# A change to a kernel

A Trainium2 kernel in Tile. Each change is traced through the code before it is run; then its result is given, and at the end why.

## The inputs

From the reference program:

~~~python
D_MODEL = 2048
BATCH = 1
SEQ = 256
DEPTH = 1
N_MIXERS = 2
ATTN_HEAD_DIM = 64
ATTN_Q_HEADS = D_MODEL // ATTN_HEAD_DIM
ATTN_KV_HEADS = 8
ATTN_GROUP = ATTN_Q_HEADS // ATTN_KV_HEADS
WINDOW = 128
ATTN_BLOCK = 128
ROPE_THETA = 10000.0
ATTN_QKV_W = (ATTN_Q_HEADS + 2 * ATTN_KV_HEADS) * ATTN_HEAD_DIM
MLSTM_HEADS = 4
MLSTM_DV = D_MODEL // MLSTM_HEADS
MLSTM_DK = MLSTM_DV // 2
MLSTM_CHUNK = 64
MLSTM_QK_W = MLSTM_HEADS * MLSTM_DK
MLSTM_V_W = MLSTM_HEADS * MLSTM_DV
MLSTM_IN_W = 2 * MLSTM_QK_W + 2 * MLSTM_V_W + 4 * MLSTM_HEADS
D_FF = 4 * D_MODEL
DEEPNORM_ALPHA = (2.0 * DEPTH) ** 0.25
DEEPNORM_BETA = (8.0 * DEPTH) ** -0.25
LN_EPS = 1e-5
HEAD_NORM_EPS = 1e-6
kernel_name = 'hybrid_swa_sink_mlstm_deepnorm_adaln'
~~~

The reference program's inputs, by name, type and shape:

~~~text
x: float32 [1, 256, 2048]
c: float32 [1, 2048]
positions: int32 [1, 256]
attn_w_qkv: float32 [1, 2048, 3072]
attn_b_qkv: float32 [1, 3072]
attn_sink: float32 [1, 32]
attn_w_o: float32 [1, 2048, 2048]
attn_b_o: float32 [1, 2048]
mlstm_w_in: float32 [0, 2048, 6160]
mlstm_b_in: float32 [0, 6160]
mlstm_norm_w: float32 [0, 2048]
mlstm_w_o: float32 [0, 2048, 2048]
mlstm_b_o: float32 [0, 2048]
mod_w: float32 [1, 2048, 12288]
mod_b: float32 [1, 12288]
mlp_w1: float32 [1, 2048, 8192]
mlp_b1: float32 [1, 8192]
mlp_w2: float32 [1, 8192, 2048]
mlp_b2: float32 [1, 2048]
ln_mix_g: float32 [1, 2048]
ln_mix_b: float32 [1, 2048]
ln_mlp_g: float32 [1, 2048]
ln_mlp_b: float32 [1, 2048]
~~~

## The kernel

This version passes the check below. Parts that the changes do not touch are left out, as marked.

~~~python
import math
from contextlib import ExitStack
import numpy as np
import concourse.bass as bass
import concourse.tile as tile
from concourse import mybir
from concourse._compat import with_exitstack
from concourse.masks import make_identity
F32 = mybir.dt.float32
F32R = mybir.dt.float32r
I32 = mybir.dt.int32
AF = mybir.ActivationFunctionType
OP = mybir.AluOpType
AX = mybir.AxisListType
PSUM = bass.MemoryType.PSUM
D = 2048
S = 256
NT = S // 128
NK = D // 128
QKV = 3072
FF = 8192
DH = 64
NH = 32
ALPHA = 2.0 ** 0.25
# ... lines 25 to 34 stand in the diff
FFP = (0, 4, 4, 0)
GMP = 1
CORD = [4, 0, 5, 1, 2, 3]
UNITS = [(k, p) for k in range(NK) for p in range(3)]
RAWS = 5
MORE = 3
NHIGH = 5
NLOW = 5
VECS = 2
def mod_chunks():
    out = []
    for which, sizes, prods in (("m", MIXG, MIXP), ("f", FFG, FFP)):
        k0 = 0
        for nk, p in zip(sizes, prods):
            out += [("w" + which, p, k0, i) for i in range(2 * p)]
            out += [("c" + which, n, k, 0) for k in range(k0 + p, k0 + nk) for n in range(2)]
            k0 += nk
    for which, p in (("m", GMP), ("f", 0)):
        out += [("rg" + which, h, i, 0) for h in range(p) for i in range(8)]
# ... lines 54 to 59 stand in the diff
    nc = tc.nc
    cst = ctx.enter_context(tc.tile_pool(name="cst", bufs=1))
    sml = ctx.enter_context(tc.tile_pool(name="sml", bufs=4))
    raws = ctx.enter_context(tc.tile_pool(name="raws", bufs=RAWS))
    whp = ctx.enter_context(tc.tile_pool(name="whp", bufs=NHIGH))
    wlp = ctx.enter_context(tc.tile_pool(name="wlp", bufs=NLOW))
    gen = ctx.enter_context(tc.tile_pool(name="gen", bufs=20))
    psum = ctx.enter_context(tc.tile_pool(name="psum", bufs=8, space=PSUM))
    def bank(name="pa"):
        return psum.tile([128, 512], F32, name=name, tag="bank")
    dram = ctx.enter_context(tc.tile_pool(name="dram", bufs=1, space=bass.MemoryType.DRAM))
    early = ExitStack()
    ctx.push(early.__exit__)
    raws2 = early.enter_context(tc.tile_pool(name="raws2", bufs=MORE))
    more = []
    def g4b(dt=F32):
        if not more:
            early.close()
            more.append(ctx.enter_context(tc.tile_pool(name="gen2", bufs=2 * MORE)))
        return more[0].tile([128, 1024], dt, tag="g4b", name="g4b")
    def g4(dt=F32):
        return gen.tile([128, 1024], dt, tag="g4", name="g4")
    def f32(x):
        return x.bitcast(F32)
    cT = cst.tile([128, NK], F32, name="cT")
    nc.sync.dma_start(cT, a["cT"])
    pack = cst.tile([128, 274], F32, name="pack")
    nc.scalar.dma_start(pack, a["pack"])
    b1 = pack[:, NK:NK + 64]
# ... lines 89 to 91 left out
    ident = cst.tile([128, 128], F32, name="ident")
    make_identity(nc, ident)
    onesr = g4(F32R)[:, :128]
    nc.vector.memset(ones := g4()[:, :128], 1.0)
    nc.vector.tensor_copy(onesr, ones)
    eps = cst.tile([128, 1], F32, name="eps")
    nc.vector.memset(eps, LN_EPS)
    both = cst.tile([128, 2], F32, name="both")
    nc.gpsimd.memset(both, 0.0)
    for base in (0, -64):
        nc.gpsimd.affine_select(out=both, in_=both, compare_op=OP.not_equal, fill=1.0, base=base,
                                pattern=[[-32, 2]], channel_multiplier=1)
    nsnk = cst.tile([128, NH], F32, name="nsnk")
    nc.vector.tensor_scalar_mul(nsnk, snk, -1.0)
    cact = cst.tile([128, NK], F32, name="cact")
# ... lines 107 to 121 stand in the diff
        nc.gpsimd.affine_select(out=msk[:, 0, 128:], in_=msk[:, 0, 128:], compare_op=OP.is_ge, fill=NEG, base=0,
                                pattern=[[-1, 128]], channel_multiplier=1)
        nc.gpsimd.affine_select(out=msk[:, 1, :128], in_=msk[:, 1, :128], compare_op=OP.is_ge, fill=NEG, base=0,
                                pattern=[[1, 128]], channel_multiplier=-1)
        return msk
    trig = cst.tile([128, 2, 3, NT, 32], F32, name="trig")
    def rotary_tables():
        tmp = g4()
        posf = cst.tile([128, NT], F32, name="posf")
        nc.vector.tensor_copy(posf, posi)
        ang, kk, nang = (v.rearrange("p (t n) -> p t n", t=NT) for v in (tmp[:, :64], tmp[:, 64:128], tmp[:, 128:192]))
        for t in range(NT):
            nc.vector.tensor_scalar(ang[:, t], invf, posf[:, t:t + 1], None, op0=OP.mult)
        magic = 12582912.0
        c1 = 6.28125
        c2 = float((np.array(2 * math.pi - c1, np.float32).view(np.uint32) & np.uint32(0xFFFFF000)).view(np.float32))
        c3 = float(np.float32(2 * math.pi - c1 - c2))
        nc.vector.tensor_scalar(kk, ang, 1.0 / (2 * math.pi), magic, op0=OP.mult, op1=OP.add)
        nc.vector.tensor_scalar_add(kk, kk, -magic)
        yield
        for cc in (c1, c2, c3):
            nc.vector.scalar_tensor_tensor(ang, kk, -cc, ang, op0=OP.mult, op1=OP.add)
        pi = float(np.float32(3.1415925))
        nc.vector.tensor_scalar(ang, ang, pi, -pi, op0=OP.min, op1=OP.max)
        yield
        nc.vector.tensor_scalar_mul(nang, ang, -1.0)
        nc.vector.tensor_tensor(nang, nang, ang, op=OP.min)
        nc.vector.tensor_scalar_add(nang, nang, float(np.float32(math.pi / 2)))
        yield
        nc.scalar.activation(trig[:, 0, 2], ang, AF.Sin)
        nc.scalar.activation(trig[:, 0, 0], nang, AF.Sin)
        yield
        nc.vector.tensor_scalar_mul(trig[:, 0, 1], trig[:, 0, 2], -1.0)
        nc.vector.tensor_scalar_mul(trig[:, 1], trig[:, 0], DH ** -0.5)
        yield
    def bias_rows(src, n):
        m = n // 512
        raw, hl, one, sel = g4(), g4(F32R)[:, :512], g4(), g4(F32R)
        nc.gpsimd.memset(raw[:, :512], 0.0)
        nc.gpsimd.memset(one, 0.0)
        v = one[:, :m * 128].rearrange("p (m n) -> p m n", m=m)
        for p in (0, 32):
            nc.gpsimd.dma_start(raw[p:p + m, :512], src.rearrange("o (m n) -> (o m) n", m=m))
            nc.gpsimd.affine_select(out=v, in_=v, compare_op=OP.not_equal, fill=1.0, base=-p,
                                    pattern=[[-1, m], [0, 128]], channel_multiplier=1)
        def split():
            nc.vector.tensor_copy(hl, raw[:, :512])
            nc.vector.tensor_sub(hl[32:32 + m], raw[32:32 + m, :512], f32(hl[32:32 + m]))
            nc.scalar.copy(sel, one)
        def add(ps, c):
            nc.tensor.matmul(ps, sel[:, c * 128:c * 128 + 128], hl, start=False, stop=True)
        return split, add
    def bias_all(src, b):
# ... lines 175 to 180 stand in the diff
            self.hs, self.ls, self.src = [], [], []
            self.free, self.home, self.used = [raws] * RAWS + [raws2] * MORE, [], 0
            self.of = []
            self.deep = True
            self.at = self.im = 0
            self.nh, self.nl = NHIGH, NLOW
            self.stop = 0
            self.pace = VECS
            self.pin = self.behind = False
            self.prev = None
            self.side = {}
        def plan(self, src, use=None, kept=0):
            self.q.append((src, use, kept))
        def loads(self):
            while len(self.raw) < len(self.q) and self.free:
                if len(self.raw) in self.side:
                    self.side.pop(len(self.raw))()
                self.home.append(self.free.pop(0))
                r = self.home[-1].tile([128, 2048], F32, name="raw")
                nc.sync.dma_start(r, self.q[len(self.raw)][0])
                self.raw.append(r)
        def freed(self, n):
            if self.deep or self.home[n] is raws:
                self.free.append(self.home[n])
        def pinned(self, i):
            if self.pin:
                tc.keep_in_program_order(i)
        def low(self):
            n = len(self.ls)
            r, kept = self.src[n]
            l = (g4, g4b)[kept - 1](F32R) if kept else wlp.tile([128, 1024], F32R, name="wl")
            self.pinned(nc.vector.tensor_sub(l, r, f32(self.hs[n])))
            self.ls.append(l)
            if n % 2:
                self.freed(self.of[n])
        def pump(self, vecs, must=0):
            while len(self.ls) < must or self.at < len(self.q):
                self.loads()
                n = len(self.hs)
                if len(self.ls) < n - 1 and len(self.ls) - self.used < self.nl or len(self.ls) < min(must, n):
                    self.low()
                    continue
                if self.at >= len(self.q) or self.at == self.stop:
                    return
                assert self.at < len(self.raw)
                src, use, kept = self.q[self.at]
                if use is not None:
                    if not vecs and n >= must:
                        return
                    vecs = max(vecs - 1, 0)
                    use(self.raw[self.at])
                    self.at += 1
                    self.freed(self.at - 1)
                    continue
                if n >= must and (n - self.used >= self.nh or kept):
                    return
                h = (g4, g4b)[kept - 1](F32R) if kept else whp.tile([128, 1024], F32R, name="wh")
                s = self.raw[self.at][:, n % 2 * 1024:n % 2 * 1024 + 1024]
                self.pinned(nc.scalar.copy(h, s))
                self.hs.append(h)
# ... lines 241 to 268 stand in the diff
                self.loads()
                if self.q[self.at][1] is None:
                    break
                self.q[self.at][1](self.raw[self.at])
                self.at += 1
                self.freed(self.at - 1)
            self.loads()
    S = Stream()
    class Mod:
        def __init__(self, chunks, width):
            self.chunks = chunks
# ... lines 280 to 282 left out
            self.n = len(chunks)
            self.i = 0
            self.first = True
            self.at = None
        def plan(self, i):
            S.plan(a["mod"][self.chunks[i]], self.step)
        def quad(self, lhsT, rhs, stop):
            w = self.w
            for j in range(4):
                i = nc.tensor.matmul(self.ps[32 * j:32 * j + 32, :w], lhsT[j] if type(lhsT) is list else lhsT,
                                     rhs[j], start=self.first, stop=stop)
                if j == 0:
                    S.pinned(i)
                    if S.behind and S.prev is not None:
                        tc.add_manual_dep(i.ins, S.prev.name, ORDER_ONLY, reason="behind")
            self.first = False
        def step(self, raw):
            w, kc, i = self.w, self.kc, self.i
            if i == 0:
                self.ps = self.at() if self.at else bank("pm")
            r = raw.rearrange("p (k j n) -> p k j n", k=kc // 2 if self.pairs else kc, j=4)
            self.i += 1
            last = self.i == self.n
            for k in range(kc):
                kt = i * kc + k
                if self.pairs:
                    if k % 2 == 0:
                        cols = [cact[:, kt + j // 2:kt + j // 2 + 1].to_broadcast([128, 32]) for j in range(4)]
                        self.quad(cols, [r[:, k // 2, j] for j in range(4)], last and k == kc - 2)
# ... lines 312 to 322 stand in the diff
        def plan(self, i):
            S.plan(a["mod"][self.chunk], self.step)
        def step(self, raw):
            S.pinned(nc.vector.tensor_tensor_reduce(out=raw, in0=raw, in1=cb, scale=1.0, scalar=0.0,
                                                    op0=OP.mult, op1=OP.add, accum_out=self.dst))
    class Group:
        def __init__(self, which, k0, nk, p, mb, dst):
            self.k0, self.nk, self.p, self.mb, self.dst = k0, nk, p, mb, dst
            self.m = Mod([MODS["w" + which, p, k0, i] for i in range(2 * p)], 64 * p) if p else None
            rows = [(self.m, i) for i in range(2 * p)]
            cols = [(Col(MODS["c" + which, n, k, 0], dst[:, n, k:k + 1]), 0)
                    for k in range(k0 + p, k0 + nk) for n in range(2)]
            self.set(rows, cols)
        def set(self, rows, cols):
            self.todo = []
            while rows or cols:
                if rows:
                    self.todo.append(rows.pop(0))
                if cols:
                    self.todo.append(cols.pop(0))
            self.n, self.planned = len(self.todo), 0
        def plan(self, n=1):
            for _ in range(n):
                if self.planned < self.n:
                    m, i = self.todo[self.planned]
                    m.plan(i)
                    self.planned += 1
        def columns(self):
            p, k0 = self.p, self.k0
            if p < self.nk:
                d, b = (v[:, :, k0 + p:k0 + self.nk] for v in (self.dst, self.mb))
                nc.vector.tensor_tensor(d, d, b, op=OP.add)
# ... lines 355 to 361 stand in the diff
            elif p == 2:
                nc.tensor.transpose(pt[:, :128], r[:, :128], ident)
                v = pt[:, :128].rearrange("p (n k q) -> p n k q", n=2, k=2)[:, :, :, 0]
            else:
                for h in range(2):
                    nc.tensor.transpose(pt[:, h * 128:h * 128 + 128], r[:, h * 128:h * 128 + 128], ident)
                v = pt[:, :256].rearrange("p (h j q) -> p j h q", h=2, j=4)[:, :, :, 0]
                for n in range(2):
                    d, b = (u[:, n, k0:k0 + 4].rearrange("p (j h) -> p j h", j=2) for u in (self.dst, self.mb))
# ... lines 371 to 376 stand in the diff
            rows, cols, self.p, self.gb = [], [], p, gb
            self.ms = []
            for h in range(p):
                m = Mod([MODS["rg" + which, h, i, 0] for i in range(8)], 256)
                m.out = lambda m=m, h=h: self.rows(m, h)
                self.ms.append(m)
                rows += [(m, i) for i in range(8)]
            self.col = cst.tile([128, NK], F32, name="col" + which)
            cols = [(Col(MODS["cg" + which, 0, k, 0], self.col[:, k:k + 1]), 0)
                    for k in range(8 * p, NK)]
# ... lines 387 to 393 stand in the diff
            v = pt[:, :256].rearrange("p (x j q) -> p j x q", x=2, j=4)[:, :, :, 0]
            d = self.col[:, 8 * h:8 * h + 8].rearrange("p (j x) -> p j x", j=4)
            b = self.gb[:, 8 * h:8 * h + 8].rearrange("p (j x) -> p j x", j=4)
            nc.vector.tensor_tensor(d, v, b, op=OP.add)
        def spread(self, g):
            d, b = self.col[:, 8 * self.p:], self.gb[:, 8 * self.p:]
            nc.vector.tensor_tensor(d, d, b, op=OP.add)
            pt = bank("pt")
            nc.tensor.matmul(pt[:NK, :128], self.col, ident, start=True, stop=True)
            r = sml.tile([NK, 128], F32, name="grow", bufs=1)
            nc.scalar.copy(r, pt[:NK, :128])
            nc.gpsimd.dma_start(self.row.rearrange("o (k n) -> (o k) n", k=NK), r)
            for h in range(2):
                nc.gpsimd.dma_start(g[h], self.row[:, h * 1024:h * 1024 + 1024].partition_broadcast(128))
            return lambda c: g[c // 2][:, (c % 2) * 512:(c % 2) * 512 + 512]
    def groups(which, sizes, prods, mb, dst):
        out, k0 = [], 0
        for nk, p in zip(sizes, prods):
            out.append(Group(which, k0, nk, p, mb, dst))
            k0 += nk
        return out
    modm = cst.tile([128, 2, NK], F32, name="modm")
    modf = cst.tile([128, 2, NK], F32, name="modf")
    m_mix = groups("m", MIXG, MIXP, modmb, modm)
# ... lines 418 to 437 stand in the diff
        for _ in range(n):
            while lp[0] < len(late) and late[lp[0]].planned == late[lp[0]].n:
                lp[0] += 1
            if lp[0] < len(late):
                late[lp[0]].plan()
    OUTS = [(c, j) for j in range(4) for c in range(4)]
    for n in range(-PRE, OUT_AT + 16):
        plan_late(SLOT_FILL[n + PRE])
        if n == X_AT:
# ... lines 447 to 453 stand in the diff
    W1_FILL = [1, 1, 1, 0, 0, 2, 0, 3, 0, 0, 0, 0, 0, 0, 0, 0]
    W1A = [(kg, fq) for p in ((0, 1), (2, 3)) for q in ((0, 1), (2, 3)) for kg in p for fq in q]
    for n, (kg, fq) in enumerate(W1A):
        left = [m.n - m.planned for m in m_ff]
        for _ in range(max(W1_FILL[n], left[2] if n == 6 else 0, left[2] + left[3] if n == 8 else 0)):
            m_ff[2 if m_ff[2].planned < m_ff[2].n else 3].plan()
        S.plan(a["w1a"][kg, fq])
    NF = FF // 128 // BLK
    for blk in range(BLK):
        for f in range(NF):
            if blk:
                if blk == 1 and f % 2:
                    if f == 1:
                        first_gf = len(S.q)
                    m_gf.plan()
                S.plan(a["w1b"][(blk - 1) * NF + f])
        for c in range(4):
            for kg in range(4):
                if blk == 1 and kg % 2:
                    m_gf.plan()
                S.plan(a["w2"][blk, c, kg], None, max(kg - 1, 0) if blk == BLK - 1 and c == 3 else 0)
    acc, xts, held, xs = {}, {}, {}, []
# ... lines 476 to 505 stand in the diff
        if new:
            acc[c] = (g4b if late_tiles else g4)()
        for t in range(NT):
            bq(pss[t], c)
            add_part(pss[t], t, c, new)
    def banks():
        return [bank() for _ in range(NT)]
    sums = [banks() for _ in range(3)]
# ... lines 514 to 552 stand in the diff
            S.pinned(nc.scalar.copy(d, ps))
        else:
            S.pinned(nc.vector.tensor_add(d, d, ps))
    def qkv(g, p):
        hh, hl = held[g]
        wh, wl = S.main()
        c = CORD[p]
        pss = half.pop(c, None) or banks()
        for k2 in (0, 2):
# ... lines 562 to 568 stand in the diff
        if g < 3:
            half[c] = pss
        else:
            evict(c, pss)
    def run(gen, mid=()):
        next(gen)
        for f in mid:
            f()
        for _ in gen:
            pass
    def idle(n):
        ps = bank()
        for _ in range(n):
            tc.keep_in_program_order(nc.tensor.matmul(
                ps, onesr, onesr[:, None, :].to_broadcast([128, 4, 128]), start=True, stop=True))
# ... lines 584 to 623 stand in the diff
        A, B = acc[c], (g4b if late_tiles else g4)()
        Av = A.rearrange("p (t h d) -> p t h d", t=NT, h=8)
        Bv = B.rearrange("p (t h d) -> p t h d", t=NT, h=8)
        def tab(n):
            return trig[:, which, n, :, None, :].to_broadcast([128, NT, 8, 32])
        halves = [slice(0, 32), slice(32, 64)]
        for x in range(2):
            nc.vector.tensor_tensor(Bv[:, :, :, halves[x]], Av[:, :, :, halves[1 - x]], tab(1 + x), op=OP.mult)
        yield A
        for x in range(2):
            nc.vector.tensor_tensor(Av[:, :, :, halves[x]], Av[:, :, :, halves[x]], tab(0), op=OP.mult)
        yield A
        nc.vector.tensor_add(A, A, B)
        yield A
    def whole(gen):
        for A in gen:
            pass
        return A
    def heads_T(A):
        out = g4()
        for pr in range(2):
            pt = bank("pt")
            for i in range(2):
                for t in range(NT):
                    c = t * 512 + (pr * 2 + i) * 128
                    nc.tensor.transpose(pt[:, i * 256 + t * 128:i * 256 + t * 128 + 128], A[:, c:c + 128], ident)
            nc.scalar.copy(out[:, pr * 512:pr * 512 + 512], pt)
        return out
    qA, qT, PS, PP, PT, oT, ys = {}, {}, {}, {}, {}, {}, {}
    def scores(n):
        j, t, rp = n // 4, n // 2 % 2, n % 2
        hs = slice((2 * j + rp) * 4, (2 * j + rp) * 4 + 4)
        pss = [bank() for _ in range(2)]
# ... lines 657 to 674 left out
        for i in range(2):
            for s in range(2):
                r = 2 * s + i
                nc.scalar.activation(P[:, r * 256:r * 256 + 256], P[:, r * 256:r * 256 + 256], AF.Exp, scale=-1.0,
                                     bias=nm[:, r:r + 1], accum_out=sm[:, r:r + 1])
# ... lines 680 to 693 left out
    def probs_T(n):
        P = PP.pop(n)
        pT = g4()
        for kt in range(NT):
            pt = bank("pt")
# ... lines 699 to 721 left out
        nc.vector.tensor_tensor(tmp, ps, gt(c), op=OP.mult)
# ... lines 723 to 738 left out
    sc = []
# ... lines 740 to 750 left out
    def project(c, j):
        pss = [bank() for _ in range(NT)]
        last = j == 3 and c == 3
        wh, wl = S.main()
# ... lines 755 to 781 left out
        for t, ps in enumerate(pss):
# ... lines 783 to 789 left out
            if j == 3:
                z = part(xs, t, c)
                nc.vector.tensor_mul(y, y, g1(c))
                nc.vector.scalar_tensor_tensor(z, z, ALPHA, y, op0=OP.mult, op1=OP.add)
                nc.vector.bn_stats(st[t][:, c], z)
    def project_0(c):
        for t in range(NT):
            y, z = part(ys, t, c), part(xs, t, c)
            nc.vector.tensor_mul(y, y, g1(c))
            nc.vector.scalar_tensor_tensor(z, z, ALPHA, y, op0=OP.mult, op1=OP.add)
    a2 = cst.tile([128, NK], F32, name="a2")
    b2 = cst.tile([128, NK], F32, name="b2")
    def ff_columns(g):
        m_ff[g].columns()
        s = slice(4 * g, 4 * g + 4)
        scf, shf = modf[:, 0], modf[:, 1]
        nc.vector.tensor_mul(a2[:, s], lnT[:, 0, s], scf[:, s])
        nc.vector.tensor_mul(b2[:, s], lnT[:, 1, s], scf[:, s])
        nc.vector.tensor_add(b2[:, s], b2[:, s], shf[:, s])
    S.nh, S.nl = NHIGH, NLOW
    kA = whole(rope(4, 0))
    run(qkv(*LATE[0]))
    qA[0] = whole(rope(0, 1))
# ... lines 813 to 820 stand in the diff
            out.append(lambda: probs_T(n - 1))
        if n < 16:
            out.append(lambda: normalise(n))
        return out
    todo = []
    S.behind = True
    for n in range(OUT_AT + 16):
        j, i = n // 4, n % 4
        if n < 16:
            scores(n)
        for f in todo:
            f()
        todo = []
# ... lines 834 to 842 stand in the diff
        mid = mids(n)
        if j < 3:
            if i == 2:
                turn = rope(j + 1, 1)
                mid += [lambda: next(turn), lambda: next(turn)]
            if i == 3:
                mid.append(lambda: qA.__setitem__(j + 1, next(turn)))
                mid.append(lambda: qT.__setitem__(j + 1, heads_T(qA[j + 1])))
        next(w, None)
        for f in mid:
            f()
        next(w, None)
        if 0 < n <= 16 and n % 2 == 0:
            todo.append(values(n - 1))
        if n == 13:
            g1 = m_gm.spread([g4(), g4()])
            st = [sml.tile([128, 4, 6], F32, name=f"st{t}", bufs=2) for t in range(NT)]
# ... lines 860 to 863 left out
    def ff_input(g):
        both, hf = [g4(F32R), g4(F32R)], g4()
        for kp in range(2):
            pt = bank("pt")
# ... lines 868 to 872 left out
            for i in range(2):
                k = 4 * g + 2 * kp + i
                s = slice((2 * kp + i) * 256, (2 * kp + i) * 256 + 256)
                hh, hl = (both[kp][:, i * 512 + x * 256:i * 512 + x * 256 + 256] for x in range(2))
                nc.scalar.activation(hh, pt[:, i * 256:i * 256 + 256], AF.Identity,
                                     scale=a2[:, k:k + 1], bias=b2[:, k:k + 1])
                if i:
                    nc.scalar.activation(hf[:, s], pt[:, i * 256:i * 256 + 256], AF.Identity,
                                         scale=a2[:, k:k + 1], bias=b2[:, k:k + 1])
# ... lines 882 to 915 left out
    for n, (kg, fq) in enumerate(W1A):
# ... lines 917 to 919 left out
        wh, wl = S.main()
        for fp in range(2):
# ... lines 922 to 924 left out
            for fi in range(2):
                o = ps[:, fi * 256:fi * 256 + 256]
                for k in range(4):
                    w = (fp * 2 + fi) * 4 + k
                    hb = ff_in(4 * kg + k)
                    hh, hl = hb[:, :256], hb[:, 256:]
                    new, end = kg % 2 == 0 and fi + k == 0, kg % 2 == 1 and fi == 1 and k == 3
# ... lines 932 to 943 left out
    def ff_hidden(blk):
        nonlocal g2
        us = []
        for f in range(NF):
# ... lines 948 to 950 left out
            wh, wl = S.main()
# ... lines 952 to 962 left out
    def ff_mm(ps, us, kg, t, w, start, stop, ks=range(4)):
        wh, wl = w
# ... lines 965 to 969 left out
    def ff_out(blk, us, c):
        pss = [bank() for _ in range(NT)]
# ... lines 972 to 980 left out
    S.stop = first_gf
# ... lines 982 to 999 left out
        S.stop = 0
# ... lines 1001 to 1013 left out
    for c in range(3):
        pss = ff_out(blk, us, c)
        base(c + 1)
        for t, ps in enumerate(pss):
# ... lines 1018 to 1020 left out
        ps = bank()
# ... lines 1022 to 1036 left out
def _layout(i):
# ... lines 1038 to 1040 left out
    mw, mb = f(i["mod_w"])[0], f(i["mod_b"])[0]
# ... lines 1042 to 1048 left out
    def chunk(kind, p, k, j):
        which = kind[-1]
        sc, sh, g = (sc_m, sh_m, g_m) if which == "m" else (sc_f, sh_f, g_f)
# ... lines 1052 to 1067 left out
    turned = np.arange(QKV)
    turned[:D] = turned[:D].reshape(4, 2, 4, DH).transpose(0, 2, 1, 3).reshape(D)
    wq = f(i["attn_w_qkv"])[0][:, turned].reshape(NK, 128, 6, 512)[:, :, CORD]
# ... lines 1071 to 1108 left out
~~~

## The check

Each version is built for the chip and then run in the instruction-level simulator with its race detector on. The run must end, and the outputs must be finite and agree with the reference within bounds. A version can fail by a data race, a semaphore race, a deadlock, NaN or inf, wrong values, a read of memory that it has not written, or a refusal by the build. The simulator fills memory that was never written with NaN and refuses most reads of bytes that still belong to an earlier tile. Tile gives a tile its slot at its first write; tiles of one tag take their slots in the order in which the code first writes them, while other ready work may be reordered; a deadlock over slots is found when the kernel is built. The race detector takes semaphore waits and drains, with what follows from them, as order. Queue order serves between TensorE's matmuls and transposes, except in the row-tile case below; on another engine it does not order a compute instruction's write after an earlier compute instruction's read, whatever the distance. It also counts as data races, when nothing orders them, two engines on one PSUM bank and 32-partition quadrant, reads included; two matmuls from different row tiles of one tiling mode into one bank and quadrant; and two Pool instructions in which different Q7 cores both read or both write the same 16 partitions, the cores being counted from each operand's start partition. A wait on an engine's compute instruction covers its earlier compute instructions. Most reads of SBUF or PSUM bytes last written under another tensor's name are refused, padding included.

## Change 1, to the kernel above

~~~diff
--- before.py
+++ after.py
@@ -25,10 +25,10 @@
 LN_EPS = 1e-5
 NEG = -1.0e30
 BLK = 4
-PRE = 4
+PRE = 2
 OUT_AT = 5
-X_AT = 15
-SLOT_FILL = (1, 1, 1, 1, 2, 1, 2, 2, 1, 2, 2, 1, 2, 2, 1, 2, 2, 1, 2, 2, 1, 2, 0, 0, 0)
+X_AT = 12
+SLOT_FILL = (1, 1, 2, 2, 2, 2, 3, 2, 1, 2, 2, 1, 2, 2, 1, 2, 2, 1, 2, 1, 0, 0, 0)
 MIXG = (1,) * 16
 MIXP = tuple(int(k < 4 or k % 2) for k in range(16))
 FFG = (4, 4, 4, 4)
@@ -54,6 +54,94 @@
         out += [("cg" + which, 0, k, 0) for k in range(8 * p, NK)]
     return {c: i for i, c in enumerate(out)}
 MODS = mod_chunks()
+SEQ = [(0, [1, 2]), (1, [3]), (2, []), ((0, 3), [4]), ((0, 4), [5]), (3, [6]), (4, [7]), (5, []),
+       ((1, 3), [8]), ((1, 4), [9]), (6, [10]), (7, [11]), (8, []), ((2, 3), [12]), ((2, 4), [13]),
+       (9, [14]), (10, [15]), (11, [])]
+XK = {0: 2, 2: 2, 4: 4, 8: 4, 12: 4}
+def first_loads():
+    out = [("m", 0, 0), ("m", 0, 1)]
+    for n, ks in SEQ:
+        out.append(("w", n))
+        out += [("m", k, i) for k in ks for i in range(2)]
+    return out
+def first_order():
+    cost = dict(gP=1.1, gD=2.37, r=.27, c=.3, a=.16, H=.55, T=.42, S=.42, h=1.0, l=1.18, u=1.37, e=.6, sp=.85, cp=.6)
+    ops = {}
+    def op(key, eng, after, rank, kind=None):
+        ops[key] = eng, cost[kind or key[0]], after, rank
+    for k in range(NK):
+        g0, g1 = ("g", k, 0), ("g", k, 1)
+        if MIXP[k]:
+            op(g0, "PE", [("m", k, 0)], 0, "gP")
+            op(g1, "PE", [("m", k, 1), g0], 0, "gP")
+            op(("r", k), "ACT", [g1], 0)
+            op(("c", k), "PE", [("r", k)], 0)
+            op(("a", k), "DVE", [("c", k)], 0)
+        else:
+            for i, g in enumerate((g0, g1)):
+                op(g, "DVE", [("m", k, i), ("cp", 3)], 2, "gD")
+            op(("a", k), "DVE", [g0, g1], 0)
+        op(("H", k), "ACT", [("a", k)], 0)
+        op(("T", k), "DVE", [("a", k)], 1)
+        op(("S", k), "DVE", [("H", k), ("T", k)], 0)
+    halves, last, freed = [], {"e": [("cp", 3)]}, []
+    for n, _ in SEQ:
+        q = type(n) is tuple
+        for x in range(2):
+            h, l = ("h", n, x), ("l", n, x)
+            op(h, "ACT", [("w", n)] + [("h",) + v for v in halves[-1:]], 1)
+            op(l, "DVE", [h] + [("l",) + v for v in halves[-1:]], 1)
+            if len(halves) >= NHIGH:
+                ops[h][2].append(freed[len(halves) - NHIGH])
+            if len(halves) >= NLOW:
+                ops[l][2].append(freed[len(halves) - NLOW])
+            halves.append((n, x))
+            freed.append(("u", n, 2 + x if q else 2 * x + 1))
+        for i in range(4):
+            ks = range(4 * n[0], 4 * n[0] + 4) if q else [UNITS[4 * n + i][0]]
+            after = [("l", n, i % 2 if q else i // 2)] + [("S", k) for k in ks] + last.get(q, [])
+            if q and i % 2 == 0:
+                after += last.get("e", [])
+            op(("u", n, i), "PE", after, 3)
+            last[q] = [("u", n, i)]
+            if q and i % 2:
+                op(("e", n, i // 2), "DVE" if n[0] else "ACT", [("u", n, i)], 1)
+                last["e"] = [("e", n, i // 2)]
+    for i in range(4):
+        op(("sp", i), "PE", [("cp", i - 1)] if i else [("u", SEQ[0][0], 1)], 4)
+        op(("cp", i), "ACT", [("sp", i)], 0)
+    loads = first_loads()
+    frees = {("g",) + v[1:] if v[0] == "m" else ("l", v[1], 1) for v in loads}
+    land, done, engine, slots, out, at = {}, {}, dict(PE=0.0, ACT=0.0, DVE=0.0), [0.0] * (RAWS + MORE), [], 4.6
+    ranks = {k: i for i, k in enumerate(ops)}
+    while ops:
+        while len(land) < len(loads) and slots:
+            v = loads[len(land)]
+            d = 2.47 * (1 + XK.get(v[1], 0) / 4 * (v[0] == "m" and v[2] == 0 and v[1] > 0))
+            at = max(at, slots.pop(0) + 2.6) + d
+            land[v] = at + .1
+        best = None
+        for key, (eng, d, after, rank) in ops.items():
+            t = engine[eng]
+            for x in after:
+                if x in done:
+                    e, end = done[x]
+                    t = max(t, end + (0 if e == eng else .35 if e == "PE" else .15))
+                elif x in land:
+                    t = max(t, land[x])
+                else:
+                    break
+            else:
+                if best is None or (round(t, 2), rank, ranks[key]) < best[0]:
+                    best = (round(t, 2), rank, ranks[key]), key, t
+        _, key, t = best
+        eng, d, _, _ = ops.pop(key)
+        engine[eng] = t + d
+        done[key] = eng, t + d
+        out.append((t, len(out), key))
+        if key in frees:
+            slots.append(t + d)
+    return [key for _, _, key in sorted(out)]
 ORDER_ONLY = mybir.DependencyInfo(mybir.DependencyClass.NoSync, mybir.DependencyReason.DATA)
 @with_exitstack
 def hybrid_kernel(ctx: ExitStack, tc: tile.TileContext, a, out: bass.AP):
@@ -107,15 +195,6 @@
     nc.scalar.activation(cact, cT, AF.Silu)
     for v in (modmb[:, 0], modfb[:, 0], gateb):
         nc.vector.tensor_scalar_add(v, v, 1.0)
-    cb = cst.tile([128, D], F32, name="cb")
-    def spread():
-        for c in range(4):
-            ps = bank()
-            for k in range(4):
-                kt = 4 * c + k
-                nc.tensor.matmul(ps[:, k * 128:k * 128 + 128], cact[:, kt:kt + 1].to_broadcast([128, 128]), ident,
-                                 start=True, stop=True)
-            nc.scalar.copy(cb[:, c * 512:c * 512 + 512], ps)
     def masks():
         msk = cst.tile([128, NT, NT * 128], F32, name="msk")
         nc.gpsimd.memset(msk, 0.0)
@@ -175,6 +254,7 @@
         for h in range(2):
             nc.gpsimd.dma_start(b[h], src[:, h * 1024:h * 1024 + 1024].partition_broadcast(128))
         return lambda c: b[c // 2][:, (c % 2) * 512:(c % 2) * 512 + 512]
+    cb = cst.tile([128, D], F32, name="cb")
     class Stream:
         def __init__(self):
             self.q, self.raw = [], []
@@ -241,28 +321,32 @@
                 self.src.append((s, kept))
                 self.of.append(self.at)
                 self.at += n % 2
-        def half(self):
-            self.loads()
+        def half(self, at):
             n = len(self.hs)
-            assert self.q[self.at][1] is None and self.at < len(self.raw)
             h = whp.tile([128, 1024], F32R, name="wh")
-            s = self.raw[self.at][:, n % 2 * 1024:n % 2 * 1024 + 1024]
+            s = self.raw[at][:, n % 2 * 1024:n % 2 * 1024 + 1024]
             self.pinned(nc.scalar.copy(h, s))
             self.hs.append(h)
             self.src.append((s, 0))
-            self.of.append(self.at)
-            self.at += n % 2
+            self.of.append(at)
+        def take(self, at):
+            self.q[at][1](self.raw[at])
+            self.freed(at)
+        def passed(self, loads, chunks):
+            self.at, self.im, self.used = loads, chunks, 2 * chunks
         def main(self):
             i = self.im
             self.pump(self.pace, 2 * i + 2)
             self.im += 1
+            return self.halves(i)
+        def halves(self, i):
             h, l = self.hs[2 * i:2 * i + 2], self.ls[2 * i:2 * i + 2]
             def at(x):
                 return lambda k, n=512: x[k * n // 1024][:, k * n % 1024:k * n % 1024 + n]
             return at(h), at(l)
         def done(self, go=True):
             self.used += 1
-            if go and not self.pin:
+            if go:
                 self.pump(self.pace)
         def vecs(self, n):
             for _ in range(n):
@@ -312,11 +396,11 @@
                 else:
                     self.quad(cact[:, kt:kt + 1].to_broadcast([128, 32]), [r[:, k, j] for j in range(4)],
                               last and k == kc - 1)
-            if last:
-                self.r = sml.tile([128, 256], F32, name="mrow", bufs=1)
+            if last and not self.at:
                 self.out()
         def out(self):
-            nc.scalar.copy(self.r[:, :self.w], self.ps[:, :self.w])
+            self.r = sml.tile([128, 256], F32, name="mrow", bufs=1)
+            S.pinned(nc.scalar.copy(self.r[:, :self.w], self.ps[:, :self.w]))
     class Col:
         def __init__(self, chunk, dst):
             self.chunk, self.dst = chunk, dst
@@ -355,7 +439,7 @@
             if not p:
                 return
             r = self.m.r
-            pt = self.m.ps[:, 128:130] if self.m.at else bank("pt")
+            pt = bank("pt")
             if self.m.pairs:
                 nc.tensor.matmul(pt[:, :2], r[:, :128], both, start=True, stop=True)
                 v = pt[:, :2].rearrange("p (n k) -> p n k", n=2)
@@ -371,6 +455,14 @@
                     nc.vector.tensor_tensor(d, v[:, 2 * n:2 * n + 2], b, op=OP.add)
                 return
             nc.vector.tensor_tensor(self.dst[:, :, k0:k0 + p], v, self.mb[:, :, k0:k0 + p], op=OP.add)
+        def turned(self):
+            self.pt = self.m.ps[:, 128:130]
+            S.pinned(nc.tensor.matmul(self.pt, self.m.r[:, :128], both, start=True, stop=True))
+        def added(self):
+            k = slice(self.k0, self.k0 + 1)
+            d, b = self.dst[:, :, k], self.mb[:, :, k]
+            v = self.pt.rearrange("p (n k) -> p n k", n=2) if self.p else d
+            S.pinned(nc.vector.tensor_tensor(d, v, b, op=OP.add))
     class Gate(Group):
         def __init__(self, which, p, gb):
             self.row = dram.tile([1, D], F32, name="row" + which)
@@ -387,7 +479,7 @@
             self.set(rows, cols)
         def rows(self, m, h):
             pt = bank("pt")
-            r = m.r
+            r = sml.tile([128, 256], F32, name="mrow", bufs=1)
             nc.scalar.copy(r, m.ps[:, :256])
             for x in range(2):
                 nc.tensor.transpose(pt[:, x * 128:x * 128 + 128], r[:, x * 128:x * 128 + 128], ident)
@@ -418,20 +510,18 @@
     m_ff = groups("f", FFG, FFP, modfb, modf)
     m_gm = Gate("m", GMP, gateb[:, 0])
     m_gf = Gate("f", 0, gateb[:, 1])
-    LATE = [(3, 3)] + [(g, p) for p in (4, 5) for g in range(4)]
+    LATE = [(3, 3), (3, 4)] + [(g, 5) for g in range(4)]
     wq = lambda g, p: S.plan(a["wqkv"][12 + (p - 3) * 4 + g])
-    SEQ = [(0, [1]), (1, [2, 3]), (2, [4]), ((0, 3), [5]), (3, [6]), (4, [7]), (5, [8]), ((1, 3), [9]),
-           (6, [10]), (7, [11]), (8, [12]), ((2, 3), [13]), (9, [14]), (10, [15]), (11, [])]
-    m_mix[0].plan(2)
-    for n, ks in SEQ:
-        if type(n) is tuple:
-            wq(*n)
+    FIRST = first_loads()
+    for v in FIRST:
+        if v[0] == "m":
+            if v[1] in XK and v[1] and v[2] == 0:
+                S.side[len(S.q)] = lambda k=v[1]: load_x(k)
+            m_mix[v[1]].plan()
+        elif type(v[1]) is tuple:
+            wq(*v[1])
         else:
-            S.plan(a["wqkv"][n])
-        for k in ks:
-            if k in (2, 4, 8, 12):
-                S.side[len(S.q)] = lambda k=k: load_x({2: 1, 4: 2, 8: 3, 12: 4}[k])
-            m_mix[k].plan(2)
+            S.plan(a["wqkv"][v[1]])
     late = [m_gm] + m_ff[:3]
     lp = [0]
     def plan_late(n):
@@ -447,7 +537,7 @@
             S.side[len(S.q)] = lambda: load_rows()
         if n + PRE < len(LATE):
             wq(*LATE[n + PRE])
-        else:
+        elif n >= OUT_AT:
             S.plan(a["wo"][OUTS[n - OUT_AT]])
     S.stop = len(S.q)
     plan_late(4)
@@ -476,30 +566,35 @@
     def part(tiles, t, c):
         return tiles[c][:, t * 512:t * 512 + 512]
     def mm3(ps, xh, xl, wh, wl, start, stop):
-        nc.tensor.matmul(ps, xh, wh, start=start, stop=False)
+        S.pinned(nc.tensor.matmul(ps, xh, wh, start=start, stop=False))
         nc.tensor.matmul(ps, xh, wl, start=False, stop=False)
         S.prev = nc.tensor.matmul(ps, xl, wh, start=False, stop=stop).ins
-    XK = [(0, 2), (2, 2), (4, 4), (8, 4), (12, 4)]
-    def load_x(n):
-        k0, nk = XK[n]
+    def load_x(k0):
+        nk = XK[k0]
         xt = g4()
-        (nc.sync if n else nc.scalar).dma_start(xt[:, :nk * 256].rearrange("p (k t) -> p k t", k=nk),
-                                                a["xT"][:, k0:k0 + nk])
+        (nc.sync if k0 else nc.scalar).dma_start(xt[:, :nk * 256].rearrange("p (k t) -> p k t", k=nk),
+                                                 a["xT"][:, k0:k0 + nk])
         for k in range(nk):
             xts[k0 + k] = xt[:, k * 256:k * 256 + 256]
     def load_rows():
         for c in range(4):
             xs.append(g4())
             nc.sync.dma_start(xs[c].rearrange("p (t n) -> p t n", t=NT), a["x"][:, :, c * 512:c * 512 + 512])
-    def modulated(k):
-        m_mix[k].columns()
-        if k % 4 == 0:
+    def part_of(k, x):
+        if k // 4 not in held:
             held[k // 4] = g4(F32R), g4(F32R)
-        hh, hl = (v[:, k % 4 * 256:k % 4 * 256 + 256] for v in held[k // 4])
-        xt, sc, sh = xts.pop(k), modm[:, 0, k:k + 1], modm[:, 1, k:k + 1]
-        tc.keep_in_program_order(nc.scalar.activation(hh, xt, AF.Identity, scale=sc, bias=sh))
-        tc.keep_in_program_order(nc.vector.tensor_scalar(xt, xt, sc, sh, op0=OP.mult, op1=OP.add))
-        tc.keep_in_program_order(nc.vector.tensor_sub(hl, xt, f32(hh)))
+        return held[k // 4][x][:, k % 4 * 256:k % 4 * 256 + 256]
+    def modulated(x, k):
+        sc, sh = modm[:, 0, k:k + 1], modm[:, 1, k:k + 1]
+        if x == "H":
+            S.pinned(nc.scalar.activation(part_of(k, 0), xts[k], AF.Identity, scale=sc, bias=sh))
+        elif x == "T":
+            full[k] = sml.tile([128, 512], F32, name="xm", tag="t2", bufs=3)[:, :256]
+            S.pinned(nc.vector.tensor_scalar(full[k], xts[k], sc, sh, op0=OP.mult, op1=OP.add))
+        else:
+            S.pinned(nc.vector.tensor_sub(part_of(k, 1), full.pop(k), f32(part_of(k, 0))))
+            xts.pop(k)
+    full = {}
     half = {}
     def evict(c, pss):
         new = c not in acc
@@ -514,39 +609,36 @@
     gv = bank("gv")
     for k, m in enumerate(m_mix):
         if m.m is not None:
-            m.m.at = lambda k=k: gv[:, k % 4 // 2 * 256:k % 4 // 2 * 256 + 256] if MIXP[k] else None
-    def units(n):
-        wh, wl = S.main()
-        for i in range(4):
-            k, p = UNITS[4 * n + i]
-            hh, hl = held[k // 4]
-            for t in range(NT):
-                s = slice(k % 4 * 256 + t * 128, k % 4 * 256 + t * 128 + 128)
-                mm3(sums[p][t], hh[:, s], hl[:, s], wh(i), wl(i), k == 0, False)
-            if k == NK - 1:
-                evict(CORD[p], sums[p])
-            if i % 2:
-                S.done()
-            yield
+            m.m.at = lambda k=k: gv[:, k // 2 % 2 * 256:k // 2 % 2 * 256 + 256]
+    def unit(wh, wl, n, i):
+        k, p = UNITS[4 * n + i]
+        hh, hl = held[k // 4]
+        for t in range(NT):
+            s = slice(k % 4 * 256 + t * 128, k % 4 * 256 + t * 128 + 128)
+            mm3(sums[p][t], hh[:, s], hl[:, s], wh(i), wl(i), k == 0, False)
+        if k == NK - 1:
+            evict(CORD[p], sums[p])
+    quarter_of = {}
+    def quarter(wh, wl, g, p, i):
+        hh, hl = held[g]
+        t = i // 2
+        if i % 2 == 0:
+            quarter_of[g, p, t] = bank()
+        for k in (i % 2 * 2, i % 2 * 2 + 1):
+            s = slice(k * 256 + t * 128, k * 256 + t * 128 + 128)
+            mm3(quarter_of[g, p, t], hh[:, s], hl[:, s], wh(k), wl(k), k == 0, k == 3)
+    def spread(c):
+        if c == 0:
+            spread_to.append(bank())
+        ps = spread_to[0]
+        for k in range(4):
+            kt = 4 * c + k
+            i = nc.tensor.matmul(ps[:, k * 128:k * 128 + 128], cact[:, kt:kt + 1].to_broadcast([128, 128]), ident,
+                                 start=True, stop=True)
+            if k == 0:
+                S.pinned(i)
+    spread_to = []
     late_tiles = []
-    def quarters(g, p):
-        hh, hl = held[g]
-        wh, wl = S.main()
-        c = CORD[p]
-        if g == 0:
-            acc[c] = g4()
-        for t in range(NT):
-            ps = bank()
-            for k2 in (0, 2):
-                for k in (k2, k2 + 1):
-                    s = slice(k * 256 + t * 128, k * 256 + t * 128 + 128)
-                    mm3(ps, hh[:, s], hl[:, s], wh(k), wl(k), k == 0, k == 3)
-                if k2:
-                    add_part(ps, t, c, g == 0)
-                    if t:
-                        S.done()
-                        S.done()
-                yield
     def add_part(ps, t, c, new):
         d = acc[c][:, t * 512:t * 512 + 512]
         if new:
@@ -562,7 +654,7 @@
             for t in range(NT):
                 for k in (k2, k2 + 1):
                     s = slice(k * 256 + t * 128, k * 256 + t * 128 + 128)
-                    mm3(pss[t], hh[:, s], hl[:, s], wh(k), wl(k), g + k == 0 or p == 3 and k == 0, False)
+                    mm3(pss[t], hh[:, s], hl[:, s], wh(k), wl(k), k == 0 and (g == 0 or p < 5), False)
             S.done()
             if k2 == 0:
                 yield
@@ -584,40 +676,53 @@
     load_x(0)
     split_bias, bq = bias_rows(a["bqkv"], QKV)
     msk = masks()
+    for _ in rotary_tables():
+        pass
     S.pin = True
     idle(12)
-    S.vecs(1)
-    idle(5)
-    S.vecs(1)
-    idle(2)
-    modulated(0)
-    idle(4)
-    S.nh, S.nl = 5, 4
-    S.pace = 0
-    tables = rotary_tables()
-    for i, (n, ks) in enumerate(SEQ):
-        u, ms = (quarters(*n) if type(n) is tuple else units(n)), list(ks)
-        for x in ("uuhuhllu", "ugughumhllu", "ugugmgughumhll")[len(ms)]:
-            if i == len(SEQ) - 1 and x in "hl":
-                continue
-            if x == "u":
-                next(u)
-            elif x == "g":
-                S.vecs(1)
-            elif x == "h":
-                S.half()
-            elif x == "l":
-                S.low()
+    S.loads()
+    nth = {n: i for i, (n, _) in enumerate(SEQ)}
+    load_of = {v: i for i, v in enumerate(FIRST)}
+    for op, *v in first_order():
+        if op == "g":
+            k, i = v
+            S.take(load_of["m", k, i])
+            if k == 0:
+                idle((5, 2)[i])
+        elif op == "r":
+            m_mix[v[0]].m.out()
+        elif op == "c":
+            m_mix[v[0]].turned()
+            if v[0] == 0:
+                idle(4)
+        elif op == "a":
+            m_mix[v[0]].added()
+        elif op in "HTS":
+            modulated(op, v[0])
+            if op == "S" and v[0] == 1:
+                split_bias()
+        elif op == "h":
+            S.half(load_of["w", v[0]])
+        elif op == "l":
+            S.low()
+        elif op == "u":
+            n, i = v
+            w = S.halves(nth[n])
+            if type(n) is tuple:
+                quarter(*w, *n, i)
             else:
-                modulated(ms.pop(0))
-        for _ in u:
-            pass
-        if i == 1:
-            spread()
-        if i == 4:
-            split_bias()
-        if 6 <= i < 11:
-            next(tables)
+                unit(*w, n, i)
+        elif op == "e":
+            (g, p), t = v
+            if g == 0 and t == 0:
+                acc[CORD[p]] = g4()
+            add_part(quarter_of.pop((g, p, t)), t, CORD[p], g == 0)
+        elif op == "sp":
+            spread(v[0])
+        elif op == "cp":
+            S.pinned(nc.scalar.copy(cb[:, v[0] * 512:v[0] * 512 + 512], spread_to[0]))
+        S.loads()
+    S.passed(len(FIRST), len(SEQ))
     S.pin = S.deep = False
     S.pace = VECS
     def rope(c, which):
@@ -813,8 +918,7 @@
     kT = []
     run(qkv(*LATE[1]), [lambda: kT.append(heads_T(kA))])
     kT = kT[0]
-    run(qkv(*LATE[2]), [lambda: qT.__setitem__(0, heads_T(qA[0]))])
-    run(qkv(*LATE[3]))
+    qT[0] = heads_T(qA[0])
     def mids(n):
         out = []
         if 0 < n <= 16:
@@ -834,9 +938,10 @@
         if n == 3:
             assert all(h is raws for h in S.home[S.at:]), "an early buffer is still in use"
             late_tiles.append(1)
-        if n < OUT_AT:
+        w = iter(())
+        if n + PRE < len(LATE):
             w = qkv(*LATE[n + PRE])
-        else:
+        elif n >= OUT_AT:
             if n == OUT_AT:
                 bo = bias_all(a["bo"], [g4b(), g4b()])
             w = project(*OUTS[n - OUT_AT])
~~~

### Trace

1. The diff, hunk by hunk.
- Constants: PRE 4→2, X_AT 15→12, SLOT_FILL recut.
- New SEQ, XK, `first_loads`, `first_order`: a build-time list schedule.
- Old `spread` removed; `cb` (cst) allocated later.
- Stream: `half(at)`, `take`, `passed`, `halves`; `done` pumps without the pin test.
- Mod: `out` allocates `mrow` (sml, bufs 1) and is delayed when `self.at` is set.
- Group: `turned` and `added` use gv columns 128:130 of a region; `Gate.rows` takes its own `mrow`.
- LATE is 6 long; planning goes through FIRST.
- `mm3` pins its first matmul; `modulated` splits into H/T/S with `xm` in tag t2.
- `unit`, `quarter`, new `spread` (one bank), `qkv` start flag, main loop, late loop.

2. Does the build-time scheduler run? Keys after `op` are `("m",k,i)` and `("w",n)`, both in `land`; all cost keys exist. `XK.get(v[1], 0) / 4 * (v[0] == "m" and ...)` short-circuits before `v[2]` for weights. Can `best` stay None? Weight 0 needs k 0,0,0,1, and m1 is loaded right after it; w3 needs k 4,4,4,5, loaded just before it; quarters (1,3) need 4..7, with m7 loaded after w4. No load a unit needs lies more than one weight behind it, against 8 raw slots. No cycle. Output is sorted by start time and every duration is positive, so a dependent always follows.

3. Indices. FIRST has 2+18+30 = 50 entries in the order of `S.q`, so `load_of` equals the queue index. `nth[n]` equals the chunk order, since `halves` is built in SEQ order and both h and l are chained. `S.passed(50, 18)` sets used = 36 = `len(hs)` = `len(ls)`. Agrees.

4. Weight slots. A unit reads `wh(i)`, half i//2, last at i = 2x+1. A quarter reads half i%2 (k in 0,1 or 2,3), last at i = 2+x. `freed.append(("u", n, 2 + x if q else 2 * x + 1))` names exactly those, and h waits for the entry five back, matching NHIGH = NLOW = 5. Raw slots: `take` frees after g, `low` after the odd half; the model frees on the same ops, so `self.raw[at]` exists when read.

5. Does a second `start=True` in gv break an open sum? All mix products share bank gv, and `turned` writes with start=True. The Trainium skill's PSUM page says such a matmul clears the bits of the whole bank in the written quadrants. If c(k) fell between g(k+1,0) and g(k+1,1), the second quad would overwrite the first. By hand: m00 lands 7.17, m01 9.64, w0 12.11, m10 14.58, m11 17.05, m20 20.76, m21 23.23, w1 25.70, m30 28.17. g01 9.64–10.74, r0 11.09, c0 11.51: before g10. g10 14.58–15.68, u(0,0) to 17.05, g11 17.05 (rank 0 wins the tie) –18.15, r1 18.5, u(0,1) 18.15–19.52, c1 19.52. g20 follows u(0,2) at 21.19. So c1 precedes g20. u(0,3) 22.29–23.66, g21 23.66–24.76, r2 25.11, sp0 to 25.61, c2 25.61, against g30 at 28.17. Later PE products (5, 7, ..) have an even Col chunk pair and weights between them, so the gap is over 9.

6. Could an unpinned quad j = 1..3 of k+1 slide before c(k)? It writes gv, which ACT's r(k) reads, so it waits for r(k) by the bank tracking; c(k) writes the same bank of gv and is earlier in code, so Tile keeps it ahead in queue order. The raw also lands later. Closed. The same order keeps `mrow` with bufs=1 safe: c(k) reads before r(k+1).

7. Bank count. sums 6 + gv 1 leaves one. It serves idle, then `spread_to`, then quarters. idle(4) comes at c0, before sp0, which waits for u(0,1). Quarters with even i wait on `last["e"]`, initially `("cp", 3)`, then the previous e. So at most 8 live banks. One spread bank is rewritten four times; `sp i` follows `cp i-1`, and Tile orders the copy and the rewrite. Each chunk writes all 128 columns afresh with start=True and nothing accumulates.

8. cb: Col chunks (`gD`) wait for `cp 3`; all 2048 columns are written by then under the one name.

9. Modulation. `a` writes modm, for products from `self.pt`, for Cols d + b (both g first). H then reads sc, sh and xt; T writes `xm`, S subtracts. T no longer overwrites xt, so H has no overwrite to fear. Three xm buffers: S(k) waits only for H(k), and the next a(k+1) is several loads away, so never four T ahead of an S. Tag t2's other users are left out; its space cannot be summed.

10. Quarters: k==0 starts, k==3 stops, in a private bank per t; e writes acc on ACT for g==0, else adds on DVE, as the model's engine says. Groups 0..2 for p 3 and 4 are covered by SEQ, group 3 by LATE[0], LATE[1]. `k == 0 and (g == 0 or p < 5)` starts a fresh bank for (3,3), (3,4) and only at g = 0 for p = 5, whose bank is carried by `half`. Bias is added once in `evict`: acc[1] and acc[2] then exist, so it adds. `split_bias()` is emitted at S(1), before any evict at k = 15.

11. Late slots. n runs −2..20: 23 entries, and SLOT_FILL has 23. Its sum is 34, as before (34 over 25 entries), so later fills agree. n = 4 plans no main chunk and executes `iter(())`; n = 5 starts wo in both places. Gate m needs 16 plans: 1,2,4,6,8,10,13,15,16, done at n = 6, before `spread` at n = 13. Heads: chunk 1 is ready by LATE[0], chunk 2 by LATE[1], chunk 3 at n = 3, ropes at n = 2, 6, 10.

12. The assert at n == 3. After the phase all 8 buffers hold loads 50..57. Through LATE[4] the queue has 8 fills + 5 mains = 13, so `S.at` ≥ 63 > 57. Holds. acc[3] then comes from g4b, first closing raws2, whose reads are all emitted.

13. g4 slots (20). First phase, after S(1): at most onesr, hl, sel, held 8, acc 5, two xT: 18. `load_rows` moves earlier: index 39 past 50, issued once item 34 is freed, roughly n = 8, formerly n ≈ 11. At n = 8..10 the other tiles (kT, v, one qT, P, pT, oT) are no more than at n = 11, where the four xs already stood. The count at n = 13 with g1 is unchanged. The attention tiles' lines are partly left out.

14. Weighing. No fault was met. The riskiest access is `turned`'s start=True in gv beside the next product; `op(("c", k), "PE", [("r", k)], 0)` with the load spacing puts it before g(k+1,0). Remaining doubt lies in g4 occupancy and tag t2, both partly unseen. The forecast is a pass.

Verdict before the run: it passes the check (chance of passing: 82 in 100).

### Result

The version passed the check.

## Why change 1 passed

A near version deadlocked:

~~~text
DeadlockException: Deadlock detected!
Tile pa_524 (needed by I-525, InstMatmult from kernel.py::569) is waiting for a slot of tag 'bank' of pool 'psum' (bufs=8); all of that tag's slots are held by gv_125, pa_119, pa_120, pa_121, pa_122, pa_123, pa_124, pa_378.
Tile raw_559 (needed by I-560, InstDMACopy from kernel.py::280) is waiting for a slot of tag 'raw' (without tag= or offset=, a tile's tag is its name) of pool 'raws2' (bufs=3); all of that tag's slots are held by raw_352, raw_376, raw_422.
[cut]
~~~

From that version to this one:

~~~diff
--- before.py
+++ after.py
@@ -85,5 +85,5 @@
         op(("T", k), "DVE", [("a", k)], 1)
         op(("S", k), "DVE", [("H", k), ("T", k)], 0)
-    halves, last, freed = [], {}, []
+    halves, last, freed = [], {"e": [("cp", 3)]}, []
     for n, _ in SEQ:
         q = type(n) is tuple
~~~

The easy break is the eighth PSUM bank. Six banks hold `sums` and one holds `gv`, so `spread_to` and each `quarter_of` tile must take turns in the last. `spread` takes its bank at `if c == 0` and keeps it until `cp 3` has read it. In `first_order`, `sp` has rank 4 and `u` has rank 3, so a ready quarter goes ahead of a remaining `sp`. Both are pinned on TensorE. Only `last = {"e": [("cp", 3)]}` makes the first even quarter wait until `cb` is finished; after that, each `e` releases the bank for the next.

The near version has `last` empty, and its build stopped with `bank` full. `gv_125` and `pa_119` to `pa_124` fit `gv` and `sums`. `pa_378` is likely the `spread` tile, and `pa_524`, wanted by the first matmul of `mm3`, is likely a quarter's. The remaining `sp` then stands behind the quarter in pinned order, so `cp 3` cannot run and `pa_378` is never freed. The wait on `raw_559` likely follows from the stall. The rule comes from the message (`bufs=8`, slots held) and from the code's ordering.

On a chip. No chip run of this version is shown, and a pass in the simulator leaves that open.

The trace in hindsight. The forecast was right. Step 7 decided it: 6 + 1 leaves one bank, and even quarters wait on `("cp", 3)` and then on the previous `e`.

Step 9 is false in "S(k) waits only for H(k)": the code gives `[("H", k), ("T", k)]`. Its conclusion on `xm` does not depend on that. Step 7 is also short in "Each chunk writes all 128 columns": each `spread` chunk writes 512 columns in four matmuls of 128, all with `start=True`, so its conclusion stands.

Step 14 called `turned` the riskiest access; the near run shows the last bank was a place that really broke.

The recounts hold: 50 loads, 36 halves, 23 fills summing to 34, and `load_rows` at 39 past 50. Steps 9 and 13 rested partly on left-out lines, for tag `t2` and the attention tiles. The pass settles both doubts for the build and the simulator.

To carry over. When a build-time schedule pins instructions whose tiles share a nearly full PSUM tag, check that no pinned instruction needing a new bank can come before the instructions that finish with the last held one.
